# Adaptive-norm transformer block with dilated and latent attention, gated output

A Trainium2 kernel in Tile, and a series of changes to it. Each change is traced through the code, then its result is given.

The kernel normalises 256 tokens of width 2048, transposes and modulates them, and keeps the result `hT` as F32R high and low parts, four tiles each. Every projection except those of `w_ada` streams weights through `raw`, `whi` and `wlo` and sums three matmul products per block into a two-slot PSUM tag `acc`. The `head` columns are accumulated over four pieces of the width. Dilated attention, latent attention, the gates and the output projection follow, with most activations in 25 shared slots of tag `u` and PSUM scratch in four slots of tag `b`. TensorE multiplies and transposes, ScalarE copies and applies table functions, VectorE does elementwise work, and all DMAs leave from `nc.sync` and `nc.scalar`; tile dependencies order everything.

## The inputs

The reference program's inputs, by name, type and shape:

~~~text
x: float32 [1, 256, 2048]
c: float32 [1, 2048]
positions: int32 [1, 256]
w_ada: float32 [1, 2048, 6144]
b_ada: float32 [1, 6144]
g_pre: float32 [1, 2048]
g_post: float32 [1, 2048]
w_in: float32 [1, 2048, 20032]
g_kv: float32 [1, 512]
w_kv_b: float32 [1, 512, 4096]
w_mla_proj: float32 [1, 2048, 2048]
w_dil_proj: float32 [1, 1024, 2048]
w_o: float32 [1, 2048, 2048]
~~~

## The kernel

This version passes the check below.

~~~python
from contextlib import ExitStack
import numpy as np
import concourse.bass as bass
import concourse.tile as tile
from concourse import mybir
from concourse._compat import with_exitstack
F32 = mybir.dt.float32
F32R = mybir.dt.float32r
I32 = mybir.dt.int32
AF = mybir.ActivationFunctionType
ALU = mybir.AluOpType
P = 128
S = 256
D = 2048
KC = D // P
EPS = 1e-6
THETA = 500000.0
NEG = -1e30
C_KVA = 3072
C_ZMLA = 3648
C_QKV = 5696
C_ZDIL = 14912
C_GLM = 15936
C_GLD = 17984
SC_MLA = 192.0 ** -0.5
SC_DIL = 128.0 ** -0.5
UL = 4
UK = 2
RAW = UL * 512
HALF = UK * 512
RAW_BUFS = 4
W_BUFS = 4
LEAD = 2
FIN = 1
H_BUFS = 3
QK_BUFS = 4
U_BUFS = 25
PIECES = ((0, 4), (4, 4), (8, 4), (12, 4))
T_ID = 0
T_FRQ = T_ID + P
T_ZER = T_FRQ + 32
T_MD0 = T_ZER + P
T_MD1 = T_MD0 + 3 * P
T_END = T_MD1 + 3 * S
def constant_table():
    t = np.zeros((P, T_END), np.float32)
    t[:, T_ID:T_ID + P] = np.eye(P, dtype=np.float32)
    r = 64
    inv = np.float32(1.0) / (np.float32(THETA) ** (np.arange(0, r, 2, dtype=np.float32) / np.float32(r)))
    t[:, T_FRQ:T_FRQ + 32] = inv.astype(np.float32)[None, :]
    rel0 = np.arange(P)[:, None] - np.arange(P)[None, :]
    rel1 = P + np.arange(P)[:, None] - np.arange(S)[None, :]
    def masks(rel):
        causal = rel >= 0
        return [causal & (rel <= 128), causal & (rel % 4 == 0), causal & (rel % 16 == 0)]
    t[:, T_MD0:T_MD0 + 3 * P] = np.where(np.concatenate(masks(rel0), 1), 0.0, NEG)
    t[:, T_MD1:T_MD1 + 3 * S] = np.where(np.concatenate(masks(rel1), 1), 0.0, NEG)
    return t
@with_exitstack
def hybrid_block(ctx: ExitStack, tc: tile.TileContext, x, c, positions, w_ada, b_ada, g_pre, g_post,
                 w_in, g_kv, w_kv_b, w_mla_proj, w_dil_proj, w_o, table, out):
    nc = tc.nc
    V, A, T = nc.vector, nc.scalar, nc.tensor
    cp = ctx.enter_context(tc.tile_pool(name="cp", bufs=1))
    wp = ctx.enter_context(tc.tile_pool(name="wp", bufs=2))
    up = ctx.enter_context(tc.tile_pool(name="up", bufs=U_BUFS))
    sp = ctx.enter_context(tc.tile_pool(name="sp", bufs=2))
    ps = ctx.enter_context(tc.tile_pool(name="ps", bufs=1, space=bass.MemoryType.PSUM))
    def slot(shape, name, dt=F32):
        return up.tile(shape, dt, tag="u", name=name)
    def acc_tile(name):
        return ps.tile([P, 2, 512], F32, tag="acc", bufs=2, name=name)
    def tp_tile(shape, name):
        return ps.tile(shape, F32, tag="b", bufs=4, name=name)
    xr = x[0].rearrange("(t p) d -> p t d", p=P)
    xn = []
    rows = cp.tile([68, P], F32, tag="rows", name="rows")
    tid = cp.tile([P, T_ZER], F32, tag="tid", name="tid")
    msk = cp.tile([P, T_END - T_ZER], F32, tag="msk", name="msk")
    nc.scalar.dma_start(rows[0:16], c[0].rearrange("(r p) -> r p", p=P))
    nc.scalar.dma_start(tid, table[:, 0:T_ZER])
    nc.scalar.dma_start(rows[16:48], b_ada[0, 0:4096].rearrange("(r p) -> r p", p=P))
    nc.scalar.dma_start(rows[48:64], g_pre[0].rearrange("(r p) -> r p", p=P))
    nc.scalar.dma_start(rows[64:68], g_kv[0].rearrange("(r p) -> r p", p=P))
    ident = tid[:, 0:P]
    frq = tid[:, T_FRQ:T_FRQ + 32]
    ones = cp.tile([P, P], F32, tag="ones", name="ones")
    V.memset(ones, 1.0)
    A.activation(rows[0:16], rows[0:16], AF.Silu)
    cols = cp.tile([P, 68], F32, tag="cols", name="cols")
    pt = tp_tile([P, 68], "pt_cols")
    T.transpose(pt, rows, ident[0:68, 0:68])
    V.tensor_copy(cols, pt)
    ccol = cols[:, 0:16]
    bsh, bsc, gpre = cols[:, 16:32], cols[:, 32:48], cols[:, 48:64]
    gkv = cols[:, 64:68]
    def rsqrt_mean(dst, ssq, n, name, w=2):
        hv = cp.tile([P, w], F32, tag=f"{name}v", name=f"{name}v")
        a = cp.tile([P, w], F32, tag=f"{name}w", name=f"{name}w")
        V.tensor_scalar(hv, ssq, 0.5 / n, 0.5 * EPS, op0=ALU.mult, op1=ALU.add)
        V.tensor_scalar(dst.bitcast(I32), hv.bitcast(I32), -0.5, 1597463007.0 - 2.0 ** 22,
                        op0=ALU.mult, op1=ALU.add)
        for _ in range(3):
            for t in range(w):
                y = dst[:, t:t + 1]
                V.tensor_scalar(a[:, t:t + 1], hv[:, t:t + 1], y, y, op0=ALU.mult, op1=ALU.mult)
            for t in range(w):
                y = dst[:, t:t + 1]
                V.scalar_tensor_tensor(y, a[:, t:t + 1], 1.5, y, op0=ALU.subtract, op1=ALU.mult, reverse0=True)
    colmul = cp.tile([P, KC], F32, tag="colmul", name="colmul")
    colsh = cp.tile([P, KC], F32, tag="colsh", name="colsh")
    def ada_steps(pi):
        a, nk = PIECES[pi]
        n = nk * P
        kb = RAW // (2 * n)
        acc = slot([P, 2, n], f"ada{pi}")
        steps = []
        src = w_ada[0].rearrange("(k p) (j d) -> p k j d", p=P, d=D)
        flat = acc.rearrange("p j n -> p (j n)")
        def one(k0, kn):
            raw = wp.tile([P, RAW], F32, tag="raw", bufs=RAW_BUFS, name=f"raw_a{pi}_{k0}")
            v = raw[:, :kn * 2 * n].rearrange("p (k j n) -> p k j n", j=2, n=n)
            for k in range(kn):
                nc.sync.dma_start(v[:, k], src[:, k0 + k, 0:2, a * P:a * P + n])
            for k in range(kn):
                kk = k0 + k
                w = raw[:, k * 2 * n:(k + 1) * 2 * n]
                if kk == 0:
                    V.tensor_scalar(flat, w, ccol[:, kk:kk + 1], None, op0=ALU.mult)
                else:
                    V.scalar_tensor_tensor(flat, w, ccol[:, kk:kk + 1], flat, op0=ALU.mult, op1=ALU.add)
        for k0 in range(0, KC, kb):
            steps.append(lambda k0=k0: one(k0, min(kb, KC - k0)))
        def finish():
            pt = tp_tile([P, 2, nk], f"pt_ada{pi}")
            for j in range(2):
                for b in range(nk):
                    T.matmul(pt[:, j, b:b + 1], acc[:, j, b * P:(b + 1) * P], ones[:, 0:1],
                             start=True, stop=True)
            V.tensor_add(colsh[:, a:a + nk], pt[:, 0, :], bsh[:, a:a + nk])
            sc = sp.tile([P, 4], F32, tag="adasc", name=f"adasc{pi}")
            V.tensor_add(sc[:, :nk], pt[:, 1, :], bsc[:, a:a + nk])
            V.scalar_tensor_tensor(colmul[:, a:a + nk], sc[:, :nk], 1.0, gpre[:, a:a + nk],
                                   op0=ALU.add, op1=ALU.mult)
        return steps, finish
    hT_h = [None] * 4
    hT_l = [None] * 4
    def make_h(pi):
        a, nk = PIECES[pi]
        for k in range(a, a + nk):
            q, b = divmod(k, 4)
            if b == 0:
                hT_h[q] = slot([P, 4, S], f"hTh{q}", F32R)
                hT_l[q] = slot([P, 4, S], f"hTl{q}", F32R)
            h = sp.tile([P, S], F32, tag="h", bufs=H_BUFS, name=f"h{k}")
            A.activation(hT_h[q][:, b, :], xnT[q][:, b, :], AF.Identity, bias=colsh[:, k:k + 1],
                         scale=colmul[:, k:k + 1])
            V.tensor_scalar(h, xnT[q][:, b, :], colmul[:, k:k + 1], colsh[:, k:k + 1],
                            op0=ALU.mult, op1=ALU.add)
            V.tensor_tensor(hT_l[q][:, b, :], h, hT_h[q][:, b, :].bitcast(F32), ALU.subtract)
    class Opd:
        def __init__(self, hi, lo):
            self.hi, self.lo = hi, lo
        def get(self, part, k, t):
            return part[k // 4][:, k % 4, t * P:(t + 1) * P]
    hT = Opd(hT_h, hT_l)
    def load(w, k0, nk, c0, n, name):
        raw = wp.tile([P, RAW], F32, tag="raw", bufs=RAW_BUFS, name=f"raw_{name}")
        nc.sync.dma_start(raw[:, :nk * n].rearrange("p (k n) -> p k n", n=n),
                          w[k0 * P:(k0 + nk) * P, c0:c0 + n].rearrange("(k p) n -> p k n", p=P))
        return raw
    def split_w(raw, m, name):
        whi = wp.tile([P, HALF], F32R, tag="whi", bufs=W_BUFS, name=f"whi_{name}")
        wlo = wp.tile([P, HALF], F32R, tag="wlo", bufs=W_BUFS, name=f"wlo_{name}")
        A.copy(whi[:, :m], raw)
        V.tensor_tensor(wlo[:, :m], raw, whi[:, :m].bitcast(F32), ALU.subtract)
        return whi, wlo
    def load_split(w, k0, nk, c0, n, name):
        raw = load(w, k0, nk, c0, n, name)
        step = HALF // 512 if n > 256 else HALF // 256
        parts = []
        for k in range(0, nk, step):
            kn = min(step, nk - k)
            parts.append((k0 + k, kn) + split_w(raw[:, k * n:(k + kn) * n], kn * n, f"{name}_{k}"))
        return parts
    def multiply(acc, opd, whi, wlo, k0, nk, n, start, stop, ts=(0, 1)):
        for ph in range(3):
            wt = wlo if ph == 2 else whi
            part = opd.lo if ph == 1 else opd.hi
            for k in range(nk):
                for t in ts:
                    T.matmul(acc[:, t, :n], opd.get(part, k0 + k, t), wt[:, k * n:(k + 1) * n],
                             start=start and ph == 0 and k == 0, stop=stop and ph == 2 and k == nk - 1)
    def unit(acc, opd, w, k0, nk, c0, n, start, stop, name):
        for k, kn, whi, wlo in load_split(w, k0, nk, c0, n, name):
            multiply(acc, opd, whi, wlo, k, kn, n, start and k == k0, stop and k + kn == k0 + nk)
    def group(opd, w, nk, c0, n, name):
        acc = acc_tile(f"acc_{name}")
        for k0 in range(0, nk, UL):
            unit(acc, opd, w, k0, UL, c0, n, k0 == 0, k0 + UL == nk, f"{name}_{k0}")
        return acc
    win = w_in[0]
    for q in range(4):
        t = slot([P, 2, 512], f"xn{q}")
        nc.sync.dma_start(t, xr[:, :, q * 512:(q + 1) * 512])
        xn.append(t)
    ssx = cp.tile([P, 2, 4], F32, tag="ssx", name="ssx")
    for q in range(4):
        for t in range(2):
            j = sp.tile([P, 768], F32, tag="sm", name=f"junk_x{q}{t}")
            A.activation(j[:, 0:512], xn[q][:, t, :], AF.Square, accum_out=ssx[:, t, q:q + 1])
    ssq = cp.tile([P, 2], F32, tag="ssq", name="ssq")
    V.reduce_sum(ssq, ssx, axis=mybir.AxisListType.X)
    rstd = cp.tile([P, 2], F32, tag="rstd", name="rstd")
    rsqrt_mean(rstd, ssq, D, "rx")
    xnT = [None] * 4
    def make_xnT(q):
        for t in range(2):
            A.activation(xn[q][:, t, :], xn[q][:, t, :], AF.Copy, scale=rstd[:, t:t + 1])
        xnT[q] = slot([P, 4, S], f"xnT{q}")
        for hp in range(2):
            pt = tp_tile([P, 2, 2, P], f"pt_x{q}{hp}")
            for b in range(2):
                for t in range(2):
                    cc = (hp * 2 + b) * P
                    T.transpose(pt[:, b, t, :], xn[q][:, t, cc:cc + P], ident)
            A.copy(xnT[q][:, 2 * hp:2 * hp + 2, :], pt.rearrange("p b t n -> p b (t n)"))
    make_xnT(0)
    gacc = [None, None]
    gg = [None, None]
    def gate_sum(n, k0):
        if k0 == 0 and n % 2 == 0:
            gacc[n // 2] = slot([P, 2, 512], f"gacc{n}")
        acc = gacc[n // 2][:, n % 2, :]
        raw = wp.tile([P, RAW], F32, tag="raw", bufs=RAW_BUFS, name=f"raw_g{n}_{k0}")
        v = raw.rearrange("p (k n) -> p k n", n=512)
        col = 2 * D + n * 512
        nc.sync.dma_start(
            v, w_ada[0, k0 * P:(k0 + UL) * P, col:col + 512].rearrange("(k p) n -> p k n", p=P))
        for k in range(UL):
            kk = k0 + k
            if kk == 0:
                V.tensor_scalar(acc, v[:, k, :], ccol[:, kk:kk + 1], None, op0=ALU.mult)
            else:
                V.scalar_tensor_tensor(acc, v[:, k, :], ccol[:, kk:kk + 1], acc, op0=ALU.mult, op1=ALU.add)
    def gate_finish(m):
        gg[m] = slot([P, 2, 512], f"gg{m}")
        for src, w, op in ((b_ada[0:1, 2 * D:3 * D], 0, ALU.add), (g_post[0:1, :], 1, ALU.mult)):
            b = slot([P, 2, 512], f"bg{m}{w}")
            nc.scalar.dma_start(b.rearrange("p a n -> p (a n)"),
                                src[:, m * 1024:(m + 1) * 1024].to_broadcast([P, 1024]))
            if w == 0:
                for a in range(2):
                    pt = tp_tile([P, 512], f"pt_g{m}{a}")
                    T.matmul(pt, ones, gacc[m][:, a, :], start=True, stop=True)
                    V.tensor_add(gg[m][:, a, :], pt, b[:, a, :])
            else:
                V.tensor_mul(gg[m], gg[m], b)
    gate_todo = [(n, k0) for n in range(4) for k0 in range(0, KC, UL)]
    def gate_some(cnt):
        for _ in range(min(cnt, len(gate_todo))):
            gate_sum(*gate_todo.pop(0))
    cosD = cp.tile([P, 2, 4, 32], F32, tag="cosD", name="cosD")
    sinD = cp.tile([P, 2, 4, 32], F32, tag="sinD", name="sinD")
    cosM = cp.tile([P, 2, 2, 64], F32, tag="cosM", name="cosM")
    sinM = cp.tile([P, 2, 2, 64], F32, tag="sinM", name="sinM")
    def rotary_tables():
        nc.sync.dma_start(msk, table[:, T_ZER:T_END])
        posi = cp.tile([2, P], I32, tag="posi", name="posi")
        nc.sync.dma_start(posi, positions[0].rearrange("(r p) -> r p", p=P))
        posf = cp.tile([2, P], F32, tag="posf", name="posf")
        V.tensor_copy(posf, posi)
        pt = tp_tile([P, 2], "pt_pos")
        T.transpose(pt, posf, ident[0:2, 0:2])
        posc = cp.tile([P, 2], F32, tag="posc", name="posc")
        V.tensor_copy(posc, pt)
        ang = cp.tile([P, 2, 32], F32, tag="ang", name="ang")
        nr = cp.tile([P, 2, 32], F32, tag="nr", name="nr")
        sn = cp.tile([P, 2, 32], F32, tag="sn", name="sn")
        cs = cp.tile([P, 2, 32], F32, tag="cs", name="cs")
        for t in range(2):
            V.tensor_scalar(ang[:, t, :], frq, posc[:, t:t + 1], None, op0=ALU.mult)
        magic = 12582912.0
        V.tensor_scalar(nr, ang, float(1.0 / (2.0 * np.pi)), magic, op0=ALU.mult, op1=ALU.add)
        V.tensor_scalar(nr, nr, magic, None, op0=ALU.subtract)
        c1 = 6.28125
        c2 = float(np.round((2.0 * np.pi - c1) * 2 ** 19) / 2 ** 19)
        c3 = float(2.0 * np.pi - c1 - c2)
        for cc in (c1, c2, c3):
            V.scalar_tensor_tensor(ang, nr, -cc, ang, op0=ALU.mult, op1=ALU.add)
        V.tensor_scalar(ang, ang, 3.1415925, -3.1415925, op0=ALU.min, op1=ALU.max)
        A.activation(sn, ang, AF.Sin)
        A.activation(cs, ang, AF.Sin, scale=0.5)
        V.tensor_mul(cs, cs, cs)
        V.tensor_scalar(cs, cs, -2.0, 1.0, op0=ALU.mult, op1=ALU.add)
        for h in range(2):
            for d in range(2):
                V.tensor_copy(cosM[:, :, h, d * 32:(d + 1) * 32], cs)
                V.tensor_scalar(sinM[:, :, h, d * 32:(d + 1) * 32], sn, 2.0 * d - 1.0, None, op0=ALU.mult)
        cs2 = cs.rearrange("p t (i two) -> p t i two", two=2)[:, :, :, 0]
        sn2 = sn.rearrange("p t (i two) -> p t i two", two=2)[:, :, :, 0]
        for h in range(4):
            for d in range(2):
                V.tensor_copy(cosD[:, :, h, d * 16:(d + 1) * 16], cs2)
                V.tensor_scalar(sinD[:, :, h, d * 16:(d + 1) * 16], sn2, 2.0 * d - 1.0, None, op0=ALU.mult)
    def rope(dst, src, cos, sin, r, name):
        m = src.shape[1]
        hf = r // 2
        t1 = sp.tile([P, 256], F32, tag="rt1", bufs=1, name=f"rt1_{name}")[:, :m * r].rearrange("p (m r) -> p m r", r=r)
        t2 = sp.tile([P, 256], F32, tag="rt2", bufs=1, name=f"rt2_{name}")[:, :m * r].rearrange("p (m r) -> p m r", r=r)
        V.tensor_tensor(t1, src, cos, ALU.mult)
        V.tensor_tensor(t2[:, :, 0:hf], src[:, :, hf:r], sin[:, :, 0:hf], ALU.mult)
        V.tensor_tensor(t2[:, :, hf:r], src[:, :, 0:hf], sin[:, :, hf:r], ALU.mult)
        V.tensor_tensor(dst, t1, t2, ALU.add)
    cosDm = cosD.rearrange("p t h r -> p (t h) r")
    sinDm = sinD.rearrange("p t h r -> p (t h) r")
    cosMm = cosM.rearrange("p t h r -> p (t h) r")
    sinMm = sinM.rearrange("p t h r -> p (t h) r")
    def dil_rope(quad):
        for s in range(2):
            for g in range(3):
                v = dil[s, g, quad].rearrange("p t (h e) -> p (t h) e", e=P)[:, :, 0:32]
                rope(v, v, cosDm, sinDm, 32, f"d{s}{g}{quad}")
    def split(hi, lo, src):
        A.copy(hi, src)
        V.tensor_tensor(lo, src, hi.bitcast(F32), ALU.subtract)
    def transpose_split(src, hi, lo, name):
        for hp in range(2):
            pt = tp_tile([P, 2, 2, P], f"pt_{name}{hp}")
            for b in range(2):
                for t in range(2):
                    cc = (hp * 2 + b) * P
                    T.transpose(pt[:, b, t, :], src[:, t, cc:cc + P], ident)
            v = pt.rearrange("p b t n -> p b (t n)")
            split(hi[:, 2 * hp:2 * hp + 2, :], lo[:, 2 * hp:2 * hp + 2, :], v)
    def softmax(srcs, mask, n, scale, name):
        sm = sp.tile([P, 768], F32, tag="sm", name=f"sm_{name}")
        st = sp.tile([P, 4], F32, tag="st", bufs=4, name=f"st_{name}")
        c0, top = 0, -3e38
        for src in srcs:
            w = src.shape[-1]
            V.tensor_tensor_reduce(sm[:, c0:c0 + w], src, mask[:, c0:c0 + w], 1.0, top,
                                   op0=ALU.add, op1=ALU.max, accum_out=st[:, 0:1])
            c0, top = c0 + w, st[:, 0:1]
        V.tensor_scalar(st[:, 1:2], st[:, 0:1], -scale, None, op0=ALU.mult)
        A.activation(sm[:, :n], sm[:, :n], AF.Exp, bias=st[:, 1:2], scale=scale, accum_out=st[:, 2:3])
        V.reciprocal(st[:, 3:4], st[:, 2:3])
        return sm, st[:, 3:4]
    def probs_t(sm, nb, name):
        pT = sp.tile([P, 6, P], F32, tag="pT", name=f"pT_{name}")
        for b0 in range(0, nb, 3):
            pt = tp_tile([P, 3, P], f"pt_p{name}{b0}")
            for b in range(3):
                T.transpose(pt[:, b, :], sm[:, (b0 + b) * P:(b0 + b + 1) * P], ident)
            A.copy(pT[:, b0:b0 + 3, :], pt)
        return pT
    def qk_t(qs, ks, name):
        pt = tp_tile([P, 4, P], f"pt_qk{name}")
        for t in range(2):
            T.transpose(pt[:, t, :], qs[t], ident)
            T.transpose(pt[:, 2 + t, :], ks[t], ident)
        qk = sp.tile([P, 4, P], F32, tag="qk", bufs=QK_BUFS, name=f"qk{name}")
        A.copy(qk, pt)
        return qk.rearrange("p (a t) n -> p a (t n)", a=2)
    md0 = msk[:, P:4 * P]
    md1 = msk[:, 4 * P:4 * P + 3 * S]
    mm = [msk[:, P:2 * P], msk[:, 0:2 * P]]
    bbT_h, bbT_l = [None, None], [None, None]
    def dil_attention(quad):
        bb = slot([P, 2, 512], f"bb{quad}")
        for h in range(4):
            hs = slice(h * P, (h + 1) * P)
            nm = f"D{quad}{h}"
            qk = [qk_t([dil[0, g, quad][:, t, hs] for t in range(2)],
                       [dil[1, g, quad][:, t, hs] for t in range(2)], f"{nm}{g}") for g in range(3)]
            for t in range(2):
                nk = (t + 1) * P
                n = 3 * nk
                srcs = []
                for gs in ((0, 1, 2),) if t == 0 else ((0, 1), (2,)):
                    sc = tp_tile([P, len(gs) * nk], f"s_{nm}{t}{gs[0]}")
                    for i, g in enumerate(gs):
                        T.matmul(sc[:, i * nk:(i + 1) * nk], qk[g][:, 0, t * P:(t + 1) * P],
                                 qk[g][:, 1, 0:nk], start=True, stop=True)
                    srcs.append(sc)
                sm, rl = softmax(srcs, md1 if t else md0, n, SC_DIL, f"{nm}{t}")
                pT = probs_t(sm, n // P, f"{nm}{t}")
                nb = 3 * (t + 1)
                pv = tp_tile([P, P], f"pv_{nm}{t}")
                for b in range(nb):
                    g, kt = divmod(b, t + 1)
                    T.matmul(pv, pT[:, b, :], dil[2, g, quad][:, kt, hs],
                             start=b == 0, stop=b == nb - 1)
                V.scalar_tensor_tensor(bb[:, t, hs], pv, rl, zd[quad][:, t, hs],
                                       op0=ALU.mult, op1=ALU.mult)
        bbT_h[quad] = slot([P, 4, S], f"bbTh{quad}", F32R)
        bbT_l[quad] = slot([P, 4, S], f"bbTl{quad}", F32R)
        transpose_split(bb, bbT_h[quad], bbT_l[quad], f"bb{quad}")
    dil = {}
    def dil_col(s, g, quad):
        return C_QKV + s * 3072 + (g * 8 + quad * 4) * P
    head = []
    for s in range(3):
        for g in range(3):
            dil[s, g, 0] = slot([P, 2, 512], f"d{s}{g}0")
            head.append((f"d{s}{g}0", dil_col(s, g, 0), 512, [(dil[s, g, 0], 0, 512)]))
    zd = [slot([P, 2, 512], f"zd{i}") for i in range(2)]
    kva = slot([P, 2, 512], "kva")
    kpe = cp.tile([P, 2, 64], F32, tag="kpe", name="kpe")
    head.append(("zd0", C_ZDIL, 512, [(zd[0], 0, 512)]))
    head.append(("kva0", C_KVA, 256, [(kva[:, :, 0:256], 0, 256)]))
    head.append(("kva1", C_KVA + 256, 320, [(kva[:, :, 256:512], 0, 256), (kpe, 256, 320)]))
    head.append(("zd1", C_ZDIL + 512, 512, [(zd[1], 0, 512)]))
    steps, finish = ada_steps(0)
    for st in steps:
        st()
    finish()
    make_h(0)
    for pi, (a, nk) in enumerate(PIECES):
        last = pi + 1 == len(PIECES)
        steps, finish = ([], None) if last else ada_steps(pi + 1)
        done = 0
        for gi, (nm, c0, n, dst) in enumerate(head):
            if pi == 0 and gi in (2, 5, 8):
                make_xnT(gi // 3 + 1)
            acc = acc_tile(f"acc_{nm}_{pi}")
            for k0 in range(a, a + nk, UL):
                kn = min(UL, a + nk - k0)
                unit(acc, hT, win, k0, kn, c0, n, k0 == a, k0 + kn == a + nk, f"{nm}_{k0}")
            for d, lo, hi in dst:
                if pi == 0:
                    A.copy(d, acc[:, :, lo:hi])
                else:
                    V.tensor_add(d, d, acc[:, :, lo:hi])
            want = min(len(steps), -(-len(steps) * (gi + 1) // (len(head) - LEAD)))
            while done < want:
                steps[done]()
                done += 1
            if not last and gi == len(head) - 1 - FIN:
                finish()
                make_h(pi + 1)
            if last and gi == 1:
                rotary_tables()
            if last and nm == "zd0":
                A.activation(zd[0], zd[0], AF.Silu)
                dil_rope(0)
                dil_attention(0)
    A.activation(zd[1], zd[1], AF.Silu)
    for g in range(3):
        for s in range(3):
            nm = f"d{s}{g}1"
            acc = group(hT, win, KC, dil_col(s, g, 1), 512, nm)
            dil[s, g, 1] = slot([P, 2, 512], nm)
            A.copy(dil[s, g, 1], acc)
    dil_rope(1)
    dil_attention(1)
    ssk = cp.tile([P, 2], F32, tag="ssk", name="ssk")
    for t in range(2):
        j = sp.tile([P, 768], F32, tag="sm", name=f"junk_kv{t}")
        A.activation(j[:, 0:512], kva[:, t, 0:512], AF.Square, accum_out=ssk[:, t:t + 1])
    rk = cp.tile([P, 2], F32, tag="rk", name="rk")
    rsqrt_mean(rk, ssk, 512, "rk")
    for t in range(2):
        V.tensor_scalar(kva[:, t, 0:512], kva[:, t, 0:512], rk[:, t:t + 1], None, op0=ALU.mult)
    ckv_h = slot([P, 4, S], "ckvh", F32R)
    ckv_l = slot([P, 4, S], "ckvl", F32R)
    for k in range(4):
        pt = tp_tile([P, 2, P], f"pt_ckv{k}")
        for t in range(2):
            T.transpose(pt[:, t, :], kva[:, t, k * P:(k + 1) * P], ident)
        h = sp.tile([P, S], F32, tag="h", bufs=H_BUFS, name=f"ckv{k}")
        V.tensor_scalar(h, pt.rearrange("p t n -> p (t n)"), gkv[:, k:k + 1], None, op0=ALU.mult)
        split(ckv_h[:, k, :], ckv_l[:, k, :], h)
    ckv = Opd([ckv_h], [ckv_l])
    kp = cp.tile([P, 2, P], F32, tag="kp", name="kp")
    for t in range(2):
        v = kpe[:, t:t + 1, :]
        rope(kp[:, t:t + 1, 0:64], v, cosM[:, t, 0:1, :], sinM[:, t, 0:1, :], 64, f"kp{t}")
    V.tensor_copy(kp[:, :, 64:128], kp[:, :, 0:64])
    pt = tp_tile([P, 2, P], "pt_kp")
    for t in range(2):
        T.transpose(pt[:, t, :], kp[:, t, :], ident)
    kpT = cp.tile([P, 2, S], F32, tag="kpT", name="kpT")
    V.memset(kpT, 0.0)
    V.tensor_copy(kpT[0:64, 0, :], pt[0:64].rearrange("p t n -> p (t n)"))
    V.tensor_copy(kpT[64:128, 1, :], pt[64:128].rearrange("p t n -> p (t n)"))
    aT_h, aT_l = [None] * 4, [None] * 4
    wkv = w_kv_b[0]
    for f in range(4):
        acc = group(hT, win, KC, C_ZMLA + f * 512, 512, f"zm{f}")
        zm = slot([P, 2, 512], f"zm{f}")
        A.activation(zm, acc, AF.Silu)
        av = slot([P, 2, 512], f"av{f}")
        for pr in range(2):
            j = 2 * f + pr
            gate_some(KC // UL // 2)
            acc = group(hT, win, KC, j * 384, 384, f"mq{j}")
            mq = slot([P, 2, 384], f"mq{j}")
            A.copy(mq, acc[:, :, 0:384])
            acc = group(ckv, wkv, 4, j * 512, 512, f"kv{j}")
            kv = slot([P, 2, 512], f"kv{j}")
            A.copy(kv, acc)
            qp = sp.tile([P, 2, P], F32, tag="h", bufs=H_BUFS, name=f"qp{j}")
            rope(qp.rearrange("p t (h r) -> p (t h) r", r=64),
                 mq.rearrange("p t (h e) -> p (t h) e", e=192)[:, :, 128:192], cosMm, sinMm, 64, f"q{j}")
            pt = tp_tile([P, 2, P], f"pt_qp{j}")
            for t in range(2):
                T.transpose(pt[:, t, :], qp[:, t, :], ident)
            qpT = sp.tile([P, 2, P], F32, tag="h", bufs=H_BUFS, name=f"qpT{j}")
            V.tensor_copy(qpT, pt)
            for h in range(2):
                nm = f"M{j}{h}"
                qk = qk_t([mq[:, t, h * 192:h * 192 + P] for t in range(2)],
                          [kv[:, t, h * S:h * S + P] for t in range(2)], nm)
                sc = tp_tile([P, 3 * P], f"s_{nm}")
                for t in (1, 0):
                    nk = (t + 1) * P
                    o = 0 if t else S
                    T.matmul(sc[:, o:o + nk], qk[:, 0, t * P:(t + 1) * P], qk[:, 1, 0:nk],
                             start=True, stop=False)
                    T.matmul(sc[:, o:o + nk], qpT[:, t, :], kpT[:, h, 0:nk], start=False, stop=True)
                sm = sp.tile([P, 768], F32, tag="sm", name=f"sm_{nm}")
                st = sp.tile([P, 8], F32, tag="stm", bufs=4, name=f"st_{nm}")
                for t in (1, 0):
                    nk = (t + 1) * P
                    o = 0 if t else S
                    V.tensor_tensor_reduce(sm[:, o:o + nk], sc[:, o:o + nk], mm[t], 1.0, -3e38,
                                           op0=ALU.add, op1=ALU.max, accum_out=st[:, t:t + 1])
                V.tensor_scalar(st[:, 2:4], st[:, 0:2], -SC_MLA, None, op0=ALU.mult)
                for t in (1, 0):
                    nk = (t + 1) * P
                    o = 0 if t else S
                    A.activation(sm[:, o:o + nk], sm[:, o:o + nk], AF.Exp, bias=st[:, 2 + t:3 + t], scale=SC_MLA,
                                 accum_out=st[:, 4 + t:5 + t])
                V.reciprocal(st[:, 6:8], st[:, 4:6])
                pT = probs_t(sm, 3, nm)
                pv = tp_tile([P, 2, P], f"pv_{nm}")
                vs = [kv[:, t, h * S + P:(h + 1) * S] for t in range(2)]
                T.matmul(pv[:, 1, :], pT[:, 0, :], vs[0], start=True, stop=False)
                T.matmul(pv[:, 1, :], pT[:, 1, :], vs[1], start=False, stop=True)
                T.matmul(pv[:, 0, :], pT[:, 2, :], vs[0], start=True, stop=True)
                hs = slice((2 * pr + h) * P, (2 * pr + h + 1) * P)
                for t in range(2):
                    V.scalar_tensor_tensor(av[:, t, hs], pv[:, t, :], st[:, 6 + t:7 + t], zm[:, t, hs],
                                           op0=ALU.mult, op1=ALU.mult)
        aT_h[f] = slot([P, 4, S], f"aTh{f}", F32R)
        aT_l[f] = slot([P, 4, S], f"aTl{f}", F32R)
        transpose_split(av, aT_h[f], aT_l[f], f"av{f}")
    aT = Opd(aT_h, aT_l)
    bbT = Opd(bbT_h, bbT_l)
    part = []
    for n in range(4):
        acc = group(hT, win, KC, C_GLD + n * 512, 512, f"gd{n}")
        sg = slot([P, 2, 512], f"sgd{n}")
        A.activation(sg, acc, AF.Sigmoid)
        acc = group(bbT, w_dil_proj[0], 8, n * 512, 512, f"yd{n}")
        V.tensor_mul(sg, sg, acc)
        part.append(sg)
    sgm = []
    for n in range(4):
        acc = group(hT, win, KC, C_GLM + n * 512, 512, f"gm{n}")
        sg = slot([P, 2, 512], f"sgm{n}")
        A.activation(sg, acc, AF.Sigmoid)
        sgm.append(sg)
    mT_h, mT_l = [], []
    for n in range(4):
        acc = group(aT, w_mla_proj[0], KC, n * 512, 512, f"ym{n}")
        V.tensor_mul(sgm[n], sgm[n], acc)
        V.tensor_add(part[n], part[n], sgm[n])
        hi = slot([P, 4, S], f"mTh{n}", F32R)
        lo = slot([P, 4, S], f"mTl{n}", F32R)
        transpose_split(part[n], hi, lo, f"m{n}")
        mT_h.append(hi)
        mT_l.append(lo)
        if n < 2:
            gate_finish(n)
    mT = Opd(mT_h, mT_l)
    ssq_o = cp.tile([P, 2, 5], F32, tag="sso", name="sso")
    xre = []
    for n in range(4):
        t = slot([P, 2, 512], f"xre{n}")
        nc.scalar.dma_start(t, xr[:, :, n * 512:(n + 1) * 512])
        xre.append(t)
    ov = [slot([P, 2, 512], f"ov{n}") for n in range(4)]
    outr = out[0].rearrange("(t p) d -> p t d", p=P)
    blocks = [(0, 512), (512, 512), (1024, 512), (1536, 256), (1792, 256)]
    def out_block(i, t, acc):
        c0, n = blocks[i]
        m, o = divmod(c0, 512)
        j = sp.tile([P, 768], F32, tag="sm", name=f"junk_o{i}{t}")
        A.activation(j[:, 0:n], acc[:, t, :n], AF.Square, accum_out=ssq_o[:, t, i:i + 1])
        V.tensor_mul(ov[m][:, t, o:o + n], acc[:, t, :n], gg[m // 2][:, m % 2, o:o + n])
    for i, (c0, n) in enumerate(blocks[:-1]):
        acc = acc_tile(f"acc_o{i}")
        step = RAW // n
        for k0 in range(0, KC, step):
            unit(acc, mT, w_o[0], k0, step, c0, n, k0 == 0, k0 + step == KC, f"o{i}_{k0}")
        for t in range(2):
            out_block(i, t, acc)
    c0, n = blocks[-1]
    acc = acc_tile("acc_last")
    step = RAW // n
    tiles = []
    for k0 in range(0, KC, step):
        tiles += load_split(w_o[0], k0, step, c0, n, f"last_{k0}")
    for t in range(2):
        for k, kn, whi, wlo in tiles:
            multiply(acc, mT, whi, wlo, k, kn, n, k == 0, k + kn == KC, (t,))
        out_block(4, t, acc)
        sq = cp.tile([P, 1], F32, tag=f"sq{t}", name=f"sq{t}")
        V.reduce_sum(sq, ssq_o[:, t, :], axis=mybir.AxisListType.X)
        ro = cp.tile([P, 1], F32, tag=f"ro{t}", name=f"ro{t}")
        rsqrt_mean(ro, sq, D, f"ro{t}", 1)
        for m in range(4):
            V.scalar_tensor_tensor(xre[m][:, t, :], ov[m][:, t, :], ro, xre[m][:, t, :],
                                   op0=ALU.mult, op1=ALU.add)
            (nc.sync if m % 2 else nc.scalar).dma_start(outr[:, t, m * 512:(m + 1) * 512], xre[m][:, t, :])
_INS = ("x", "c", "positions", "w_ada", "b_ada", "g_pre", "g_post", "w_in", "g_kv", "w_kv_b",
        "w_mla_proj", "w_dil_proj", "w_o")
def kernel(**inputs):
    import concourse.bacc as bacc
    from concourse.bass_utils import run_bass_kernel_spmd
    nc = bacc.Bacc("TRN2", target_bir_lowering=False, num_devices=1)
    arrays, args = {}, []
    for name in _INS:
        a = np.ascontiguousarray(inputs[name])
        arrays[f"in_{name}"] = a
        args.append(nc.dram_tensor(f"in_{name}", a.shape, mybir.dt.from_np(a.dtype), kind="ExternalInput").ap())
    tab = constant_table()
    arrays["table"] = tab
    args.append(nc.dram_tensor("table", tab.shape, F32, kind="ExternalInput").ap())
    args.append(nc.dram_tensor("out", (1, S, D), F32, kind="ExternalOutput").ap())
    with tile.TileContext(nc) as tc:
        hybrid_block(tc, *args)
    r = run_bass_kernel_spmd(nc, [arrays], core_ids=[0])
    return r.results[0]["out"]
~~~

## The check

Each version is built for the chip and then run in the instruction-level simulator with its race detector on. The run must end, and the outputs must be finite and agree with the reference within bounds. A version can fail by a data race (a PSUM bank conflict among them), a semaphore race, a deadlock, NaN or inf, wrong values, a read of memory that it has not written, or a refusal by the build. The simulator fills memory that was never written with NaN and refuses most reads of bytes that still belong to an earlier tile. Tile gives a tile its slot at its first write; tiles of one tag take their slots in the order in which the code first writes them, while other ready work may be reordered; a deadlock over slots is found when the kernel is built.

## Change 1, to the kernel above

~~~diff
--- before.py
+++ after.py
@@ -33,7 +33,8 @@
 LEAD = 2
 FIN = 1
 H_BUFS = 3
-QK_BUFS = 4
+QK_BUFS = 8
+DIL_SPLIT = (1,)
 U_BUFS = 25
 PIECES = ((0, 4), (4, 4), (8, 4), (12, 4))
 T_ID = 0
@@ -354,14 +355,24 @@
                 T.transpose(pt[:, b, :], sm[:, (b0 + b) * P:(b0 + b + 1) * P], ident)
             A.copy(pT[:, b0:b0 + 3, :], pt)
         return pT
-    def qk_t(qs, ks, name):
+    def qk_t(qs, ks, name, parts=True):
         pt = tp_tile([P, 4, P], f"pt_qk{name}")
         for t in range(2):
             T.transpose(pt[:, t, :], qs[t], ident)
             T.transpose(pt[:, 2 + t, :], ks[t], ident)
-        qk = sp.tile([P, 4, P], F32, tag="qk", bufs=QK_BUFS, name=f"qk{name}")
-        A.copy(qk, pt)
-        return qk.rearrange("p (a t) n -> p a (t n)", a=2)
+        made = []
+        for i in range(2 if parts else 1):
+            made.append(sp.tile([P, 4, P], F32R if parts else F32, tag="qk", bufs=QK_BUFS, name=f"qk{i}{name}"))
+        if parts:
+            split(*made, pt)
+        else:
+            A.copy(made[0], pt)
+        return [m.rearrange("p (a t) n -> p a (t n)", a=2) for m in made]
+    def scores(dst, qk, t, nk, stop=True):
+        pairs = ((0, 0), (1, 0), (0, 1)) if len(qk) == 2 else ((0, 0),)
+        for i, (a, b) in enumerate(pairs):
+            T.matmul(dst, qk[a][:, 0, t * P:(t + 1) * P], qk[b][:, 1, 0:nk],
+                     start=i == 0, stop=stop and i + 1 == len(pairs))
     md0 = msk[:, P:4 * P]
     md1 = msk[:, 4 * P:4 * P + 3 * S]
     mm = [msk[:, P:2 * P], msk[:, 0:2 * P]]
@@ -380,8 +391,7 @@
                 for gs in ((0, 1, 2),) if t == 0 else ((0, 1), (2,)):
                     sc = tp_tile([P, len(gs) * nk], f"s_{nm}{t}{gs[0]}")
                     for i, g in enumerate(gs):
-                        T.matmul(sc[:, i * nk:(i + 1) * nk], qk[g][:, 0, t * P:(t + 1) * P],
-                                 qk[g][:, 1, 0:nk], start=True, stop=True)
+                        scores(sc[:, i * nk:(i + 1) * nk], qk[g], t, nk)
                     srcs.append(sc)
                 sm, rl = softmax(srcs, md1 if t else md0, n, SC_DIL, f"{nm}{t}")
                 pT = probs_t(sm, n // P, f"{nm}{t}")
@@ -480,12 +490,19 @@
     pt = tp_tile([P, 2, P], "pt_kp")
     for t in range(2):
         T.transpose(pt[:, t, :], kp[:, t, :], ident)
-    kpT = cp.tile([P, 2, S], F32, tag="kpT", name="kpT")
-    V.memset(kpT, 0.0)
-    V.tensor_copy(kpT[0:64, 0, :], pt[0:64].rearrange("p t n -> p (t n)"))
-    V.tensor_copy(kpT[64:128, 1, :], pt[64:128].rearrange("p t n -> p (t n)"))
+    kph = cp.tile([P, S], F32R, tag="kph", name="kph")
+    kpl = cp.tile([P, 2, S], F32R, tag="kpl", name="kpl")
+    kz = sp.tile([P, S], F32, tag="h", bufs=H_BUFS, name="kz")
+    V.memset(kz, 0.0)
+    flat = pt.rearrange("p t n -> p (t n)")
+    A.copy(kph, flat)
+    for h in range(2):
+        r, o = slice(h * 64, (h + 1) * 64), slice((1 - h) * 64, (2 - h) * 64)
+        V.tensor_tensor(kpl[r, h, :], flat[r], kph[r].bitcast(F32), ALU.subtract)
+        V.tensor_copy(kpl[o, h, :], kz[o])
     aT_h, aT_l = [None] * 4, [None] * 4
     wkv = w_kv_b[0]
+    mqs, mq_done = {}, 0
     for f in range(4):
         acc = group(hT, win, KC, C_ZMLA + f * 512, 512, f"zm{f}")
         zm = slot([P, 2, 512], f"zm{f}")
@@ -494,9 +511,15 @@
         for pr in range(2):
             j = 2 * f + pr
             gate_some(KC // UL // 2)
-            acc = group(hT, win, KC, j * 384, 384, f"mq{j}")
-            mq = slot([P, 2, 384], f"mq{j}")
-            A.copy(mq, acc[:, :, 0:384])
+            while mq_done < 384 * (j + 1):
+                acc = group(hT, win, KC, mq_done, 512, f"mq{mq_done // 512}")
+                for i in range(mq_done // 384, (mq_done + 511) // 384 + 1):
+                    lo, hi = max(mq_done, 384 * i), min(mq_done + 512, 384 * (i + 1))
+                    if lo == 384 * i:
+                        mqs[i] = slot([P, 2, 384], f"mq{i}")
+                    A.copy(mqs[i][:, :, lo - 384 * i:hi - 384 * i], acc[:, :, lo - mq_done:hi - mq_done])
+                mq_done += 512
+            mq = mqs[j]
             acc = group(ckv, wkv, 4, j * 512, 512, f"kv{j}")
             kv = slot([P, 2, 512], f"kv{j}")
             A.copy(kv, acc)
@@ -506,8 +529,12 @@
             pt = tp_tile([P, 2, P], f"pt_qp{j}")
             for t in range(2):
                 T.transpose(pt[:, t, :], qp[:, t, :], ident)
-            qpT = sp.tile([P, 2, P], F32, tag="h", bufs=H_BUFS, name=f"qpT{j}")
-            V.tensor_copy(qpT, pt)
+            qst = sp.tile([P, 2, S], F32R, tag="qst", name=f"qst{j}")
+            flat = pt.rearrange("p t n -> p (t n)")
+            for h in range(2):
+                r, o = slice(h * 64, (h + 1) * 64), slice((1 - h) * 64, (2 - h) * 64)
+                A.copy(qst[r, h, :], flat[r])
+                V.tensor_tensor(qst[o, h, :], flat[r], qst[r, h, :].bitcast(F32), ALU.subtract)
             for h in range(2):
                 nm = f"M{j}{h}"
                 qk = qk_t([mq[:, t, h * 192:h * 192 + P] for t in range(2)],
@@ -516,9 +543,10 @@
                 for t in (1, 0):
                     nk = (t + 1) * P
                     o = 0 if t else S
-                    T.matmul(sc[:, o:o + nk], qk[:, 0, t * P:(t + 1) * P], qk[:, 1, 0:nk],
-                             start=True, stop=False)
-                    T.matmul(sc[:, o:o + nk], qpT[:, t, :], kpT[:, h, 0:nk], start=False, stop=True)
+                    scores(sc[:, o:o + nk], qk, t, nk, False)
+                    qr = qst[:, h, t * P:(t + 1) * P]
+                    T.matmul(sc[:, o:o + nk], qr, kph[:, 0:nk], start=False, stop=False)
+                    T.matmul(sc[:, o:o + nk], qr, kpl[:, h, 0:nk], start=False, stop=True)
                 sm = sp.tile([P, 768], F32, tag="sm", name=f"sm_{nm}")
                 st = sp.tile([P, 8], F32, tag="stm", bufs=4, name=f"st_{nm}")
                 for t in (1, 0):
@@ -620,7 +648,7 @@
 def kernel(**inputs):
     import concourse.bacc as bacc
     from concourse.bass_utils import run_bass_kernel_spmd
-    nc = bacc.Bacc("TRN2", target_bir_lowering=False, num_devices=1)
+    nc = bacc.Bacc("TRN2", target_bir_lowering=False, num_devices=1, dynamic_dma_scratch_size=1024)
     arrays, args = {}, []
     for name in _INS:
         a = np.ascontiguousarray(inputs[name])
~~~

The change splits q and k into F32R high and low parts for the scores, packs the rotary part into `qst`, `kph` and `kpl`, computes `mq` in 512-column groups, and shrinks the DMA scratch. Two things are to be checked: whether the `qst` products with `kph` and `kpl` sum to the rotary score, and whether 25 `u` slots cover every live tile when `mqs` entries are written ahead.

`flat` holds head 0's 64 rotary rows on partitions 0–63 and head 1's on 64–127. For head `h`, `A.copy(qst[r, h, :], flat[r])` puts the high part on `r`, and the subtraction puts the low part on `o`. `kp` carries the key twice, so `kph` has its high part on both halves; `kpl[:, h]` has its low part on `r` and zeros on `o`. Over 128 partitions `kph` yields hi·hi + lo·hi and `kpl` yields hi·lo, added with `start=False` to the group `scores` opened.

When `kv6` is due, `u` holds `hT` 8, `bbT` 4, `ckv` 2, `gacc` 2, `aT` 6, `zm3`, `mq6`, `mq7`: 25. The matmuls of `acc_kv7` need no new `u` slot and find the second `acc` slot free, and they are the last readers of `ckv`. Its two slots serve `kv6` and `av3`; `mq6` and `kv6` end without `kv7`. At `sgd3`, again 25 are held, and the `yd3` matmuls free `bbT`.

The pools total 219.5 KiB against 224 less a 1,024-byte scratch, and a split head needs six of eight `qk` slots.

Verdict: it passes the check.

Result: the version passed the check.

## Change 2, on top of change 1

~~~diff
--- before.py
+++ after.py
@@ -383,7 +383,7 @@
             hs = slice(h * P, (h + 1) * P)
             nm = f"D{quad}{h}"
             qk = [qk_t([dil[0, g, quad][:, t, hs] for t in range(2)],
-                       [dil[1, g, quad][:, t, hs] for t in range(2)], f"{nm}{g}") for g in range(3)]
+                       [dil[1, g, quad][:, t, hs] for t in range(2)], f"{nm}{g}", quad in DIL_SPLIT) for g in range(3)]
             for t in range(2):
                 nk = (t + 1) * P
                 n = 3 * nk
@@ -648,7 +648,7 @@
 def kernel(**inputs):
     import concourse.bacc as bacc
     from concourse.bass_utils import run_bass_kernel_spmd
-    nc = bacc.Bacc("TRN2", target_bir_lowering=False, num_devices=1, dynamic_dma_scratch_size=1024)
+    nc = bacc.Bacc("TRN2", target_bir_lowering=False, num_devices=1)
     arrays, args = {}, []
     for name in _INS:
         a = np.ascontiguousarray(inputs[name])
~~~

The change makes `dil_attention` split q and k only for quads in `DIL_SPLIT`, and returns the DMA scratch to its default size. Two things are to be checked: whether all pools, with eight `qk` buffers, `qst`, `kph` and `kpl`, fit in SBUF beside the default scratch, and whether the `u` slots suffice for `mqs`, `kv`, `zm` and `av` alongside the longer-lived tiles.

Per partition, `up` takes 25 tiles of 4 KiB, 100 KiB. `wp` takes four `raw` of 8 KiB and four each of `whi` and `wlo` of 4 KiB, 64 KiB. `cp` takes `msk` 5, four rotary tables 4, `kpl` 2, `kph` and `kp` 1 each, and smaller tiles, 18.2 KiB in all. `sp` takes eight `qk` 16, `sm` and `pT` 12, `qst` 4, `h` 3, `rt1` and `rt2` 2, and small statistics, 37.3 KiB.

The sum is 219.5 KiB. The Trainium skill's SBUF page gives about 208 KiB usable once the 16 KiB descriptor scratch is reserved, which the constructor now does by default. After `cp`, `wp` and `up`, about 25.8 KiB remain for `sp`.

When `kv6` is due, `u` holds 25 tiles, and the `acc_kv7` matmuls free `ckv`'s two, so that place stands. It is never reached: slots are dealt when `TileContext` closes, and the pools close earlier, inside `hybrid_block`. The build has no room for `sp`.

Verdict: the build refuses it.

Result: the version was refused by the build.

~~~text
ValueError: Not enough space for pool "sp" with 37.3125 kb per partition, max_allocated=0 in MemoryType.SB. There was 25.6875 kb per partition left
  Pool allocated at kernel.py:68
  line 662, in kernel: hybrid_block(tc, *args)
~~~

## Change 3, on top of change 1

~~~diff
--- before.py
+++ after.py
@@ -383,7 +383,7 @@
             hs = slice(h * P, (h + 1) * P)
             nm = f"D{quad}{h}"
             qk = [qk_t([dil[0, g, quad][:, t, hs] for t in range(2)],
-                       [dil[1, g, quad][:, t, hs] for t in range(2)], f"{nm}{g}") for g in range(3)]
+                       [dil[1, g, quad][:, t, hs] for t in range(2)], f"{nm}{g}", quad in DIL_SPLIT) for g in range(3)]
             for t in range(2):
                 nk = (t + 1) * P
                 n = 3 * nk
@@ -511,15 +511,9 @@
         for pr in range(2):
             j = 2 * f + pr
             gate_some(KC // UL // 2)
-            while mq_done < 384 * (j + 1):
-                acc = group(hT, win, KC, mq_done, 512, f"mq{mq_done // 512}")
-                for i in range(mq_done // 384, (mq_done + 511) // 384 + 1):
-                    lo, hi = max(mq_done, 384 * i), min(mq_done + 512, 384 * (i + 1))
-                    if lo == 384 * i:
-                        mqs[i] = slot([P, 2, 384], f"mq{i}")
-                    A.copy(mqs[i][:, :, lo - 384 * i:hi - 384 * i], acc[:, :, lo - mq_done:hi - mq_done])
-                mq_done += 512
-            mq = mqs[j]
+            acc = group(hT, win, KC, j * 384, 384, f"mq{j}")
+            mq = slot([P, 2, 384], f"mq{j}")
+            A.copy(mq, acc[:, :, 0:384])
             acc = group(ckv, wkv, 4, j * 512, 512, f"kv{j}")
             kv = slot([P, 2, 512], f"kv{j}")
             A.copy(kv, acc)
~~~

The change splits q and k in `dil_attention` only for quads in `DIL_SPLIT`, and computes `mq` once per head pair in a 384-column group. Two things are to be checked: whether the 25 `u` slots let `mq`, `kv` and `av` each be first written in code order, and whether `scores` forms a complete product for both the one-tile and two-tile lists from `qk_t`.

When `kv6` is written, `u` holds `hT` 8, `bbT` 4, `ckv` 2, `gacc` 2, `aT` 6, `zm3`, `mq6` and `kv6`: 25. `av3` comes next, after `pv_M60`. The remaining readers of `mq6` are the transposes into `pt_qkM61`, the `b` tile right after `pv_M60`; they need no `u` slot, and `b` has four slots with the earlier score tiles already read. They run, `mq6` ends, and `av3` takes its slot. `mq7` follows the end of `kv6`, again 25. `kv7` is copied from `acc_kv7`, whose matmuls are the last readers of `ckv`, so two slots are free by then.

In quad 0 `qk_t` returns one F32 tile, and `pairs` is `((0, 0),)`: one full product with `start` and `stop` both true. With two tiles `pairs` gives hi·hi, lo·hi and hi·lo, starting on the first and, in quad 1, stopping on the third.

A head of quad 1 writes six `qk` tiles into eight slots, so all three groups stand together until the score matmuls have read them.

Verdict: it passes the check.

Result: the version passed the check.

## Change 4, on top of change 1

~~~diff
--- before.py
+++ after.py
@@ -33,7 +33,7 @@
 LEAD = 2
 FIN = 1
 H_BUFS = 3
-QK_BUFS = 8
+QK_BUFS = 4
 DIL_SPLIT = (1,)
 U_BUFS = 25
 PIECES = ((0, 4), (4, 4), (8, 4), (12, 4))
@@ -383,7 +383,7 @@
             hs = slice(h * P, (h + 1) * P)
             nm = f"D{quad}{h}"
             qk = [qk_t([dil[0, g, quad][:, t, hs] for t in range(2)],
-                       [dil[1, g, quad][:, t, hs] for t in range(2)], f"{nm}{g}") for g in range(3)]
+                       [dil[1, g, quad][:, t, hs] for t in range(2)], f"{nm}{g}", quad in DIL_SPLIT) for g in range(3)]
             for t in range(2):
                 nk = (t + 1) * P
                 n = 3 * nk
~~~

The change lowers `QK_BUFS` from 8 to 4 and splits q and k in `dil_attention` only for quads in `DIL_SPLIT`. Two things are to be checked: whether the `u` slots hold all live tiles while `mqs` entries are written ahead of use, and whether four `qk` slots suffice for the tiles one head of either quad writes before its scores release any.

When `kv6` is due, `u` holds `hT` 8, `bbT` 4, `ckv` 2, `gacc` 2, `aT` 6, `zm3`, `mq6` and `mq7`: 25. The `acc_kv7` matmuls use the second `acc` slot and are the last readers of `ckv`, which frees two. The writing ahead is covered.

A head of quad 0 writes three `qk` tiles. Quad 1 is in `DIL_SPLIT`, so its head writes six, and the list is built before any score. `qk0D100`, `qk1D100`, `qk0D101` and `qk1D101` fill the four slots; `qk0D102` is the fifth.

Their last readers are the `t` = 1 scores into `s_D1010`. In tag `b` that tile follows `pt_pD1000` and `pv_D100`, which need the `t` = 0 softmax over all three groups, hence `qk0D102`. The circle is closed. `bb1` is then never written, so `gacc0`, later in `u`, gets no turn. `raw_g0_0`, `raw_g0_4`, `raw_g0_8` and `raw_g0_12` keep the four `raw` slots unread, and `raw_mq1_0` waits too.

Verdict: it deadlocks.

Result: the version deadlocked.

~~~text
DeadlockException: Deadlock detected!
Tile qk0D102_4063 (needed by I-4065, InstTensorCopy from kernel.py::326) is waiting for a slot of tag 'qk' of pool 'sp' (bufs=4); all of that tag's slots are held by qk0D100_4045, qk0D101_4054, qk1D100_4046, qk1D101_4055.
Tile raw_mq1_0_4939 (needed by I-4940, InstDMACopy from kernel.py::170) is waiting for a slot of tag 'raw' of pool 'wp' (bufs=4); all of that tag's slots are held by raw_g0_0_4641, raw_g0_12_4932, raw_g0_4_4647, raw_g0_8_4926.
If the tiles on a line above must be live at the same time, raise bufs= for their tag or give some of them another tag.
  line 661, in kernel: with tile.TileContext(nc) as tc:
~~~
